# A change to a kernel

A Trainium2 kernel in raw Bass. Each change is traced through the code before it is run; then its result is given, and at the end why.

## The inputs

From the reference program:

~~~python
D_MODEL = 1024
BATCH = 1
SEQ = 256
DEPTH = 1
HEAD_DIM = 64
N_HEADS_A = D_MODEL // (2 * HEAD_DIM)
N_HEADS_B = D_MODEL // (2 * HEAD_DIM)
WIDTH_A = N_HEADS_A * HEAD_DIM
WIDTH_B = N_HEADS_B * HEAD_DIM
MIX_WIDTH = WIDTH_A + WIDTH_B
N_IDX_HEADS = 8
IDX_DIM = 64
TOPK_MAX = 256
D_FF = 2816
N_BUCKETS = 32
MAX_DISTANCE = 128
SPARSE_BLOCK = 32
SB_BLOCK = 128
N_SUBLAYERS = 3
N_MOD = 3 * N_SUBLAYERS
EPS = 1e-6
IN_SIZES = [WIDTH_A, WIDTH_A, WIDTH_A, N_IDX_HEADS * IDX_DIM, IDX_DIM, N_IDX_HEADS,
            WIDTH_B, WIDTH_B, WIDTH_B]
IN_COLS = sum(IN_SIZES)
IN_SPLITS = list(np.cumsum(IN_SIZES)[:-1])
FOURIER_GROUPS = 4
FOURIER_WIDTH = D_MODEL // 2
FOURIER_GROUP_DIM = FOURIER_WIDTH // FOURIER_GROUPS
MLA_HEADS = 8
QK_NOPE_DIM = 64
QK_ROPE_DIM = 32
V_HEAD_DIM = (D_MODEL // 2) // MLA_HEADS
Q_LORA_RANK = 384
KV_LORA_RANK = 256
Q_BLOCK = 128
ROPE_THETA = 10000.0
NORM_EPS = 1e-6
N_ADA = 9
SPLIT_1 = FOURIER_WIDTH
SPLIT_2 = SPLIT_1 + Q_LORA_RANK
def setup_inputs(seed=0):
    out = dict(first_inputs(seed))
    for name, value in second_inputs(seed + 1).items():
        if name != "x":
            out[name + "_2"] = value
    return out
def setup_inputs(seed=0):
    import zlib
    import numpy as np
    out = dict(_drawn_inputs(seed))
    spreads = {}
    factors = {'g_out_a': 5.218,
     'g_out_b': 5.179,
     'ada_b_2': 4.914,
     'ffn1_norm_2': 8.0,
     'mix_norm_2': 8.0,
     'q_norm_2': 8.0,
     'w_q_up_2': 8.0,
     'kv_norm_2': 8.0,
     'w_kv_up_2': 3.713,
     'w_mla_out_2': 3.765,
     'ffn2_norm_2': 55.033,
     'final_norm_2': 8.753}
    for name, (base, spread) in spreads.items():
        noise = np.random.default_rng([zlib.crc32(name.encode()), seed]).standard_normal(out[name].shape)
        drawn = base * np.exp(spread * noise) if base else spread * noise
        out[name] = __import__('jax').numpy.asarray(drawn.astype(out[name].dtype))
    for name, factor in factors.items():
        out[name] = (out[name] * factor).astype(out[name].dtype)
    return out
~~~

## The kernel

This version passes the check below. Parts that the changes do not touch are left out, as marked.

~~~python
from contextlib import ExitStack
import concourse.bass as bass
from concourse import mybir
F32 = mybir.dt.float32
F32R = mybir.dt.float32r
I32 = mybir.dt.int32
ALU = mybir.AluOpType
ACT = mybir.ActivationFunctionType
AX = mybir.AxisListType
P = 128
D = 1024
S = 256
T = S // P
KD = D // P
F = 2816
FC = 256
NC = F // FC
NB = 512
PIECE = 2048
H = 8
DH = 64
Q = 32
CAUSAL = 384
TOPK = 64
# ... lines 25 to 32 left out
SLOT_A, SLOT_B, SLOT_D, SLOT_E = 0, 1, 2, 3
# ... lines 34 to 36 left out
QL, KVL = 384, 256
def program(nc, a, out):
    ctx = ExitStack()
    with ctx:
# ... lines 41 to 46 left out
        nT = sb("nT", [P, KD, S])
# ... lines 48 to 66 left out
        vec_col = sb("vec_col", [P, 2, P])
        mod_col = sb("mod_col", [P, 6, 2, KD])
        c_in = sb("c_in", [P, 2, KD])
        c_act = sb("c_act", [P, 2, KD])
# ... lines 71 to 78 left out
        ps = ctx.enter_context(nc.psum_tensor("ps", [P, 8, NB], F32))
# ... lines 80 to 93 left out
        acc_flat = carve(0, 2 * ADA)
# ... lines 95 to 101 stand in the diff
        gate_folds = vec_rows[:, 1, 2 * Q:4 * Q].rearrange("p (i q) -> p i q", q=Q)
# ... lines 103 to 105 left out
        TQI, TQB, TKB, TKA, TQA = range(5)
# ... lines 107 to 141 left out
        w_used = [sem(f"w_used{s}") for s in range(4)]
# ... lines 143 to 152 left out
        toe_sb = sem("toe_sb")
# ... lines 154 to 160 stand in the diff
        pick_ready = sem("pick_ready")
        folded = sem("folded")
# ... lines 163 to 182 left out
        row_mm, row_silu, row_tr = map(sem, ["row_mm", "row_silu", "row_tr"])
# ... lines 184 to 192 left out
        r_mm, r_out, loga_ready, a_exp, a_masked, ob_mm, ob_out = map(
            sem, ["r_mm", "r_out", "loga_ready", "a_exp", "a_masked", "ob_mm", "ob_out"])
        l_mm, l_out, lmax_ready, p_exp, p_tr, pT_out, oa_mm, oa_out = map(
            sem, ["l_mm", "l_out", "lmax_ready", "p_exp", "p_tr", "pT_out", "oa_mm", "oa_out"])
# ... lines 197 to 200 left out
        trig_arg, trig_done, trig_ready = map(sem, ["trig_arg", "trig_done", "trig_ready"])
        lat_sq, lat_ready, lat_tr, lat_out, lat_hi, lat_lo = map(
            sem, ["lat_sq", "lat_ready", "lat_tr", "lat_out", "lat_hi", "lat_lo"])
        up_out, qk_ready, qk_tr, qkT_out = map(sem, ["up_out", "qk_ready", "qk_tr", "qkT_out"])
        ya_out, yb_out = map(sem, ["ya_out", "yb_out"])
        s_mm, smax_ready, s_exp, s_tr, sT_out, om_mm, om_out = map(
            sem, ["s_mm", "smax_ready", "s_exp", "s_tr", "sT_out", "om_mm", "om_out"])
        omT_mm, omT_out, omT_hi, omT_lo = map(sem, ["omT_mm", "omT_out", "omT_hi", "omT_lo"])
# ... lines 209 to 219 stand in the diff
            "F1": (a["w_ffn_gate"][0, 1], a["w_ffn_up"][0, 1], a["w_ffn_down"][0, 1]),
            "F2": (a["ffn1_w_gate_2"][0], a["ffn1_w_up_2"][0], a["ffn1_w_down_2"][0]),
# ... lines 222 to 225 left out
        ada_steps = {
            "F0": [(w1, 2 * D, 3 * D, 0), (w1, 5 * D, 3 * D, 0)],
            "F1": [(w1, 8 * D, D, 0), (w2, 0, 3 * D, 1)],
# ... lines 229 to 237 stand in the diff
            "F2": [(0, 1, 3, 4), (D, 1, 4, 4)],
            "F2 late": [(ADA, 1, 6, 5), (ADA + D, 1, 7, 5)],
# ... lines 240 to 248 left out
        n_gates = {"F0": 0, "F1": 2, "F2": 4, "F3": 5}
# ... lines 250 to 260 stand in the diff
        w_out = a["w_out"][0].rearrange("(k p) n -> p k n", p=P)
        w_out2 = a["w_out_2"][0].rearrange("(k p) n -> p k n", p=P)
        GROUPS1 = [("vb", 3144), ("qi", 1536), ("qb", 2120), ("kb", 2632), ("ka", 512), ("qa", 0), ("va", 1024)]
        KI = 1
# ... lines 265 to 271 left out
        for stage, after in AFTER.items():
# ... lines 273 to 278 left out
        PAIRS = KD // 2
        TRB = {"F0": 0, "M1": 8, "O1": 16, "F1": 20, "F2": 28, "M2": 36, "O2": 44, "F3": 48}
        def raw(s, n=PIECE):
            return e_raw[:, 0:n] if s == SLOT_E else w_raw[:, s, 0:n]
        def hi(s, n=PIECE):
            return e_hi[:, 0:n] if s == SLOT_E else w_hi[:, s, 0:n]
        def lo(s, n=PIECE):
            return e_lo[:, 0:n] if s == SLOT_E else w_lo[:, s, 0:n]
# ... lines 287 to 293 left out
        def gate_up(f, half, c):
            first = isinstance(c, int) and c == 0
            if half:
                if first:
                    return FIRST_B[f], B0[f] if FIRST_B[f] == SLOT_B else D0[f]
                return SLOT_B, c + (B0[f] if FIRST_B[f] == SLOT_B else B0[f] - 1)
            if first:
                return SLOT_E, STAGES.index(f)
            return SLOT_A, c + (A0[f] - 1)
# ... lines 303 to 306 left out
        def piece2(name):
            i = ORDER2.index(name)
# ... lines 309 to 321 stand in the diff
        OUT0 = {"F0": 0, "M1": 3, "F1": 5, "F2": 8, "M2": 11, "F3": 13}
# ... lines 323 to 339 left out
        def _(sp):
# ... lines 341 to 346 left out
            def load(s, use, parts):
                raw_free(s, use)
                for dst, src in parts:
                    sp.dma_start(dst, src).then_inc(raw_loaded[s], 16)
            def load_k4(s, use, src, k0, c0, n, nk=4):
                dst = raw(s, nk * n).rearrange("p (k n) -> p k n", n=n)
                m = nk // 2
                load(s, use, [(dst[:, 0:m], src[:, k0:k0 + m, c0:c0 + n]),
                              (dst[:, m:nk], src[:, k0 + m:k0 + nk, c0:c0 + n])])
            def load_gu(f, half, c):
                wg, wu, _ = ffn_w[f]
                s, use = gate_up(f, half, c)
                dst = raw(s).rearrange("p (k g n) -> p k g n", g=2, n=FC)
                raw_free(s, use)
                for g, w in enumerate((wg, wu)):
                    src = w.rearrange("(k p) n -> p k n", p=P)[:, 4 * half:4 * half + 4, bass.ds(c * FC, FC)]
                    sp.dma_start(dst[:, :, g, :], src).then_inc(raw_loaded[s], 16)
            def load_down(f, c):
                s, use = down_piece(f, c)
                src = ffn_w[f][2].rearrange("(c p) n -> p c n", p=P)
                dst = raw(s).rearrange("p (k n) -> p k n", n=D)
# ... lines 368 to 371 left out
            def load_ada(f, half, j):
# ... lines 373 to 375 left out
                src = w.rearrange("(p j) n -> p j n", j=KD)
                wait(sp, ada_done[half], j + n_ada[f])
                settle(j)
                sp.dma_start(ada_raw[:, half, 0:n], src[:, bass.ds(j, 1), c0:c0 + n].rearrange("p a n -> p (a n)")
                             if not isinstance(j, int) else src[:, j, c0:c0 + n]).then_inc(ada_loaded[half], 16)
            def ffn_loads(f, next_e, next_b):
                if f != "F0":
# ... lines 383 to 390 stand in the diff
                    load_ada(f, 0, c - 1)
# ... lines 392 to 412 left out
            sp.dma_start(c_in[:, 0, :], a["c"].rearrange("a (p j) -> (a p) j", j=KD)).then_inc(c_loaded, 16)
            sp.dma_start(c_in[:, 1, :], a["c_2"].rearrange("a (p j) -> (a p) j", j=KD)).then_inc(c_loaded, 16)
            sp.dma_start(rel_in[0:BUCKETS, :], a["rel_bias"]).then_inc(rel_loaded, 16)
            sp.dma_start(onehot[0:BUCKETS, :], a["onehot"]).then_inc(rel_loaded, 16)
# ... lines 417 to 434 stand in the diff
            sp.dma_start(toe_dram.rearrange("(p n) -> p n", p=P), toe_bc.rearrange("p h n -> p (h n)"))\
# ... lines 436 to 438 left out
            def load2(name):
# ... lines 440 to 444 left out
                elif what == "q_up":
                    dst = raw(s, 3 * QL).rearrange("p (k n) -> p k n", n=QL)
                    src = a["w_q_up_2"][0].rearrange("(k p) n -> p k n", p=P)[:, :, h * QL:(h + 1) * QL]
# ... lines 448 to 450 left out
                else:
# ... lines 452 to 477 stand in the diff
            sp.dma_start(dft[:], a["dft_s"].rearrange("(k p) n -> p k n", p=P)).then_inc(dft_loaded, 16)
            sp.dma_start(dftd[:], a["dft_d"].rearrange("p (k n) -> p k n", n=P)).then_inc(dft_loaded, 16)
            wkv = a["w_kv_up_2"][0].rearrange("(k p) n -> p k n", p=P)
            dst = raw(SLOT_D).rearrange("p (k n) -> p k n", n=D)
# ... lines 482 to 569 left out
        def _(act):
            copy = lambda o, i: act.activation(o, i, ACT.Copy)
            def split_hi(s, use, n=PIECE):
                act.wait_ge(raw_loaded[s], use * 32 + 32)
                wait(act, w_used[s], use)
                copy(hi(s, n), raw(s, n)).then_inc(hi_ready[s], 1)
# ... lines 576 to 582 left out
            def norm_hi(f, t, pairs):
                for j in pairs:
                    act.wait_ge(n_ready, 2 * (TRB[f] + PAIRS * t + j + 1))
                    cols = slice(t * P, (t + 1) * P)
                    copy(nT_hi[:, 2 * j:2 * j + 2, cols], nT[:, 2 * j:2 * j + 2, cols]).then_inc(n_hi, 1)
# ... lines 588 to 592 left out
            def boundary(stage, then=lambda: None):
# ... lines 594 to 598 left out
                    output_squares(stage, 1)
# ... lines 600 to 608 stand in the diff
                i = FFN.index(f) * NC
                split_hi(*down_piece(f, c - 1))
                if isinstance(c, int) and c == 1:
                    act.wait_ge(row_tr, FFN.index(f) + 1)
# ... lines 613 to 623 left out
                if not (isinstance(c, int) and c == NC - 1):
# ... lines 625 to 631 stand in the diff
            def ffn(f, next_e=None, next_b=None, n=PIECE):
# ... lines 633 to 671 left out
            def transposed_group(g, i):
                used(act, piece1(0, g))
                for b in range(2):
                    copy(qkT[:, i, 2 * b:2 * b + 2, :],
                         ps[:, 2 * (g % 2) + b, :].rearrange("p (k n) -> p k n", n=S)).then_inc(grp_out, 1)
            def row_group(g, i):
                used(act, piece1(0, g))
                for t in range(T):
                    copy(v_row[:, i, t, :], ps[:, 2 * (g % 2) + t, :]).then_inc(grp_out, 1)
            def out_squares(half, i):
                for t in range(T):
# ... lines 683 to 685 left out
            split_hi(*ki_piece, KD * 72)
# ... lines 687 to 732 stand in the diff
            for h in range(H):
# ... lines 734 to 738 left out
                copy(e_sb[:, h, :], ps[:, 6 + h % 2, 0:CAUSAL]).then_inc(pT_out, 1)
# ... lines 740 to 845 left out
        def _(dve):
            steps = [0]
            def link(ins):
                steps[0] += 1
                ins.then_inc(dve_step, 1)
                dve.wait_ge(dve_step, steps[0])
            def split_lo(s, use, n=PIECE):
                dve.wait_ge(hi_ready[s], use + 1)
                dve.tensor_tensor(lo(s, n), raw(s, n), hi(s, n).bitcast(F32), ALU.subtract).then_inc(lo_ready[s], 1)
            def norm_row(f, t):
                rms_ready(dve, f"{f} {t}")
                dve.tensor_scalar(y_row[:, t, :], x_res[:, t, :], stat[:, 8 + t:9 + t], None, ALU.mult).then_inc(y_ready, 1)
            def norm_cols(f, t, pair):
                cols = mod_col[:, NORM[f]]
                dve.wait_ge(n_tr, TRB[f] + PAIRS * t + pair + 1)
                for i in range(2):
                    k = 2 * pair + i
                    dve.tensor_scalar(nT[:, k, t * P:(t + 1) * P], ps[:, norm_bank(f, t, pair), i * P:(i + 1) * P],
                                      cols[:, 0, k:k + 1], cols[:, 1, k:k + 1], ALU.mult, ALU.add).then_inc(n_ready, 1)
            def norm_lo(f, t, pair):
                k, c = slice(2 * pair, 2 * pair + 2), slice(t * P, (t + 1) * P)
                dve.wait_ge(n_hi, TRB[f] + PAIRS * t + pair + 1)
                dve.tensor_tensor(nT_lo[:, k, c], nT[:, k, c], nT_hi[:, k, c].bitcast(F32), ALU.subtract).then_inc(n_lo, 1)
            def fold(acc, at, dst):
                return dve.tensor_reduce(dst, acc[:, at:at + D].rearrange("p (r q) -> p r q", q=Q), AX.X, ALU.add,
                                         apply_transpose=True)
            def fold_all(group):
                f = group.split()[0]
                for half in range(len(ada_steps[f])):
                    dve.wait_ge(ada_done[half], n_ada[f] + KD)
                for i, (at, *_) in enumerate(fold_cols.get(group, [])):
                    last = fold(acc_flat, at, folds[:, i, :])
                for i in fold_gates.get(group, []):
                    last = fold(acc_flat, gates[f][i][0], gate_folds[:, i, :])
                last.then_inc(folded, 1)
# ... lines 881 to 970 left out
            def updated(stage, t):
                if stage in POST:
                    rms_ready(dve, f"post {stage} {t}")
                    dve.scalar_tensor_tensor(x_res[:, t, :], y_row[:, t, :], stat[:, 10 + t:11 + t], x_res[:, t, :],
                                             ALU.mult, ALU.add).then_inc(h_done, 1)
                else:
# ... lines 977 to 987 stand in the diff
                    updated(stage, 1)
                    return
# ... lines 990 to 1012 stand in the diff
                    dve.tensor_copy(vec_col[:, b, 0:VECS[b]], ps[:, 7, b * P:b * P + VECS[b]]).then_inc(vec_ready, 1)
# ... lines 1014 to 1017 left out
            link(dve.tensor_reduce(pick[:, 0:Q], ident[:].rearrange("p (r q) -> p q r", q=Q), AX.X, ALU.add))
# ... lines 1019 to 1047 stand in the diff
            norm_lo("F0", 0, 1)
            split_lo(*gate_up("F0", 1, 0))
# ... lines 1050 to 1053 left out
            for pair in range(1, PAIRS):
                norm_cols("F0", 1, pair)
                norm_lo("F0", 1, pair - 1)
# ... lines 1057 to 1072 stand in the diff
                    link(dve.scalar_tensor_tensor(ki2[:, t, half * DH:(half + 1) * DH], kw_row[:, t, 0:DH], stat[:, 14 + t:15 + t],
                                                  gki[:], ALU.mult, ALU.mult))
            dve.sem_inc(ki_ready, 1)
# ... lines 1076 to 1083 stand in the diff
                    cols = slice(0, S) if t else slice(S, CAUSAL)
                    w = wi[:, t * H + h:t * H + h + 1]
# ... lines 1086 to 1091 left out
            def topk(first, last):
                for r in range(first, last):
                    for t in (1, 0):
                        cols = slice(0, S) if t else slice(S, CAUSAL)
                        src = score if r == 0 else work
                        dve.max(stat[:, 48 + 8 * t:56 + 8 * t], src[:, cols]).then_inc(top_found, 1)
                    for t in (1, 0):
                        cols = slice(0, S) if t else slice(S, CAUSAL)
                        src = score if r == 0 else work
                        dve.wait_ge(top_found, 2 * r + 2 - t)
# ... lines 1102 to 1135 stand in the diff
                dve.sem_inc(l_out, 1)
# ... lines 1137 to 1140 left out
                dve.sem_inc(lmax_ready, 1)
# ... lines 1142 to 1148 stand in the diff
                link(dve.tensor_scalar(v, v, stat[:, 12 + t:13 + t], None, ALU.mult))
# ... lines 1150 to 1355 left out
        def _(pe):
# ... lines 1357 to 1360 left out
            def weights(s, use):
                pe.wait_ge(lo_ready[s], use + 1)
# ... lines 1363 to 1427 left out
            def last_downs(f):
                i = FFN.index(f) * NC
                (s0, use0), (s1, use1) = down_piece(f, NC - 2), down_piece(f, NC - 1)
                for t in range(T):
# ... lines 1432 to 1436 left out
                    if t:
                        last.then_inc(w_used[s0], 1)
                    weights(s1, use1)
                    pe.wait_ge(ht_lo, NC + i)
                    for n in range(2):
# ... lines 1442 to 1456 stand in the diff
                    for t in range(T):
                        last = pe.transpose(ps[:, 0, j * S + t * P:j * S + (t + 1) * P], h_act[:, t, j * P:(j + 1) * P], ident[:])
                last.then_inc(row_tr, 1)
            def sum_folds(f):
                pe.wait_ge(folded, FOLDS.index(f) + 1)
                n = len(fold_cols.get(f, []))
                if n:
                    last = pe.matmul(ps[:, fold_bank(f), 0:n * Q], pick,
                                     folds[:, 0:n, :].rearrange("p n r -> p (n r)"), start=True, stop=True)
                for i in fold_gates.get(f, []):
# ... lines 1467 to 1476 stand in the diff
                body(f, NC - 2, end=lambda: sum_folds(f))
# ... lines 1478 to 1488 left out
            for b in range(2):
# ... lines 1490 to 1511 stand in the diff
            def group_half(g, half, first_norm=None):
                s, use = piece1(half, g)
                weights(s, use)
                col_group(s, half, 2 * (g % 2), first_norm, 1 if g >= KI else 0).then_inc(w_used[s], 1)
            def value_half(g, half):
                s, use = piece1(half, g)
                weights(s, use)
                row_group(s, [ps[:, 2 * (g % 2) + t, :] for t in range(T)], NB, None, 4 * half,
# ... lines 1520 to 1541 stand in the diff
            for t in range(T):
# ... lines 1543 to 1548 stand in the diff
            for h in range(H):
# ... lines 1550 to 1552 left out
                k = kiT[DH * (h % 2):DH * (h % 2) + DH, :]
# ... lines 1554 to 1561 stand in the diff
            group_half(3, 0)
# ... lines 1563 to 1565 left out
            for h in range(H):
# ... lines 1567 to 1572 left out
                pe.matmul(ps[:, 4 + h % 4, S:CAUSAL], k[:, P:S], q[:, P:S], start=True, stop=True,
                          skip_group_check=True).then_inc(z_mm, 1)
# ... lines 1575 to 1579 left out
            for h in range(H):
                if h >= 4:
                    pe.wait_ge(r_out, h - 3)
                else:
                    pe.wait_ge(z_out, h + 5)
                b = ps[:, 4 + h % 4, :]
# ... lines 1586 to 1603 stand in the diff
                o = [ps[:, 2 + t, h * DH:(h + 1) * DH] for t in range(T)]
# ... lines 1605 to 1650 left out
            for t in range(T):
                for n, (s, use) in enumerate((out1[0, 0], out1[0, 1])):
                    weights(s, use)
                    row_group(s, banks[n], NB, None, 0, stop=True, tiles=(t,)).then_inc(w_used[s] if t else out_bank, 1)
            ffn("F1")
            ffn("F2")
            def half2(name, n, banks, first_norm=None):
                s, use = piece2(name)
                h = int(name[-1])
# ... lines 1660 to 1673 stand in the diff
            pe.wait_ge(gate_small, n_gates["F3"])
# ... lines 1675 to 1856 left out
~~~

## The check

Each version is built for the chip and then run in the instruction-level simulator with its race detector on. The run must end, and the outputs must be finite and agree with the reference within bounds. A version can fail by a data race, a semaphore race, a deadlock, NaN or inf, wrong values, a read of memory that it has not written, or a refusal by the build. The simulator fills memory that was never written with NaN and refuses most reads of bytes that still belong to an earlier tile.

## Change 1, to the kernel above

~~~diff
--- before.py
+++ after.py
@@ -95,7 +95,7 @@
         ada_raw = carve(2 * ADA, 2, ADA)
         last_gain = carve(4 * ADA, D)
         e_raw = carve(4 * ADA, PIECE)
-        first_acc = nT[:, 0:D // S, :].rearrange("p k n -> p (k n)")
+        first_acc = nT[:, 0:2 * D // S, :].rearrange("p k n -> p (k n)")
         first_raw = carve(2 * ADA, 3, 2 * D)
         pick = carve(18688, P)
         folds = carve(18688 + P, 4, Q)
@@ -154,7 +154,7 @@
         toe_stored = sem("toe_stored")
         bias_loaded = sem("bias_loaded")
         rel_ready = sem("rel_ready")
-        first_sum, scale_mm = map(sem, ["first_sum", "scale_mm"])
+        first_sum, shift_mm, last_row = map(sem, ["first_sum", "shift_mm", "last_row"])
         first_loaded = [sem(f"first_loaded{s}") for s in range(3)]
         ada_loaded = [sem(f"ada_loaded{s}") for s in range(2)]
         ada_done = [sem(f"ada_done{s}") for s in range(2)]
@@ -209,11 +209,11 @@
         top_found, top_taken, o_ready, ob_ready = map(sem, ["top_found", "top_taken", "o_ready", "ob_ready"])
         SMALL = 16 * 13
         VECS = (104, 101)
-        A0 = {"F0": 0, "M1": NC, "F1": NC + 8, "F2": 2 * NC + 8, "M2": 3 * NC + 8, "F3": 3 * NC + 19}
-        B0 = {"F0": 0, "M1": NC, "F1": NC + 9, "F2": 2 * NC + 8, "M2": 3 * NC + 8, "F3": 3 * NC + 20}
-        D0 = {"F0": 0, "M1": NC - 1, "F1": NC, "F2": 2 * NC, "M2": 3 * NC - 1, "F3": 3 * NC}
+        A0 = {"F0": 0, "M1": NC, "F1": NC + 6, "F2": 2 * NC + 6, "M2": 3 * NC + 6, "F3": 3 * NC + 17}
+        B0 = {"F0": 0, "M1": NC, "F1": NC + 6, "F2": 2 * NC + 6, "M2": 3 * NC + 6, "F3": 3 * NC + 18}
+        D0 = {"F0": 0, "M1": NC - 1, "F1": NC + 5, "F2": 2 * NC + 4, "M2": 3 * NC + 3, "F3": 3 * NC + 4}
         STAGES = ["F0", "M1", "F1", "F2", "M2", "F3"]
-        FIRST_B = {"F0": SLOT_B, "F1": SLOT_D, "F2": SLOT_B, "F3": SLOT_D}
+        FIRST_B = {"F0": SLOT_B, "F1": SLOT_B, "F2": SLOT_B, "F3": SLOT_D}
         FFN = ["F0", "F1", "F2", "F3"]
         ffn_w = {
             "F0": (a["w_ffn_gate"][0, 0], a["w_ffn_up"][0, 0], a["w_ffn_down"][0, 0]),
@@ -229,9 +229,10 @@
             "F2": [(w2, 3 * D, 3 * D, 1), (w2, 6 * D, 2 * D, 1)],
             "F3": [(w2, 8 * D, D, 1)],
         }
-        FOLDS = ["start", "F0", "F0 late", "F1", "F2", "F2 late", "F3"]
+        FOLDS = ["shift", "scale", "F0", "F0 late", "F1", "F2", "F2 late", "F3"]
         fold_cols = {
-            "start": [(0, 0, 0, 0)],
+            "shift": [(0, 0, 0, 0)],
+            "scale": [(0, 0, 1, 0)],
             "F0": [(D, 0, 3, 1), (2 * D, 0, 4, 1)],
             "F0 late": [(4 * D, 0, 6, 2), (5 * D, 0, 7, 2)],
             "F1": [(ADA, 1, 0, 3), (ADA + D, 1, 1, 3)],
@@ -250,11 +251,12 @@
         n_vecs = {"F0": 4, "F1": 7, "F2": 8, "F3": 9}
         gate_uses = {"F0": (0, 1), "M1": (1, 1), "F1": (0, 2), "F2": (0, 3), "M2": (1, 2), "F3": (0, 4)}
         def fold_bank(group):
-            return 1 if group == "start" else (7 if group.endswith("late") else 3)
+            return 1 if group in ("shift", "scale") else (7 if group.endswith("late") else 3)
         def gate_bank(group):
             return 6 if group.endswith("late") else 2
         n_ada = {"F0": 0, "F1": 8, "F2": 16, "F3": 24}
-        FIRST = [(0, 0), (0, 1), (1, 0), (0, 2), (1, 1), (0, 3), (1, 2), (1, 3)]
+        FIRST = [(0, 0), (0, 1), (0, 2), (0, 3), (1, 0), (1, 1), (1, 2), (1, 3)]
+        ON_PE = 2
         gain_at = {1: (0, 80), 2: (0, 88), 3: (1, 72), 4: (1, 80), 5: (1, 88)}
         w_in = a["w_in"][0].rearrange("(k p) n -> p k n", p=P)
         w_in2 = a["w_in_2"][0].rearrange("(k p) n -> p k n", p=P)
@@ -309,13 +311,17 @@
             if i == 0:
                 return SLOT_E, STAGES.index("M2")
             return (SLOT_B, B0["M2"] + i // 2) if i % 2 else (SLOT_A, A0["M2"] + i // 2 - 1)
+        SEQ1 = [(0, 0), (1, 0), "ki"] + [(half, g) for g in range(1, 7) for half in (1, 0)] + ["out 1 0", "out 1 1", "out 0 0", "out 0 1"]
+        SLOTS1 = [SLOT_E, SLOT_B] + [(SLOT_A, SLOT_D, SLOT_B)[i % 3] for i in range(len(SEQ1) - 2)]
+        def seq1(what):
+            i = SEQ1.index(what)
+            s = SLOTS1[i]
+            base = {SLOT_A: A0["M1"], SLOT_B: B0["M1"], SLOT_D: D0["M1"], SLOT_E: STAGES.index("M1")}[s]
+            return s, base + SLOTS1[:i].count(s)
         def piece1(half, g):
-            if half:
-                return SLOT_B, B0["M1"] + g
-            return (SLOT_E, STAGES.index("M1")) if g == 0 else (SLOT_A, A0["M1"] + g - (1 if g < KI else 0))
-        ki_piece = SLOT_A, A0["M1"] + KI - 1
-        out1 = {(1, 0): (SLOT_B, B0["M1"] + 7), (1, 1): (SLOT_D, D0["M1"]),
-                (0, 0): (SLOT_A, A0["M1"] + 7), (0, 1): (SLOT_B, B0["M1"] + 8)}
+            return seq1((half, g))
+        ki_piece = seq1("ki")
+        out1 = {(h, n): seq1(f"out {h} {n}") for h in range(2) for n in range(2)}
         kv_up = SLOT_D, D0["M2"]
         def used(e, piece):
             e.wait_ge(w_used[piece[0]], piece[1] + 1)
@@ -383,8 +389,8 @@
                     load_gu(f, 0, 1)
                 load_gu(f, 1, 1)
                 if f == "F0":
-                    sp.wait_ge(first_sum, 4)
-                    sp.wait_ge(scale_mm, 4)
+                    sp.wait_ge(first_sum, KD - 2)
+                    sp.wait_ge(shift_mm, 2)
                 wait(sp, h_done, 2 * NORM[f])
                 def chunk(c):
                     load_down(f, c - 1)
@@ -417,18 +423,23 @@
             src = w1.rearrange("(p j) n -> p j n", j=KD)
             def load_first(i):
                 if i >= 3:
-                    m, q = FIRST[i - 3]
-                    sp.wait_ge(scale_mm if m else first_sum, q + 1)
+                    j = i - 3
+                    if j in (2, 3):
+                        sp.wait_ge(shift_mm, j - 1)
+                    else:
+                        sp.wait_ge(first_sum, j + 1 if j < 2 else j - 1)
                 m, q = FIRST[i]
-                sp.dma_start(first_raw[:, i % 3, :].rearrange("p (j n) -> p j n", n=D), src[:, 2 * q:2 * q + 2, m * D:(m + 1) * D])\
-                    .then_inc(first_loaded[i % 3], 16)
+                for row in range(2):
+                    sp.dma_start(first_raw[:, i % 3, row * D:(row + 1) * D], src[:, 2 * q + row, m * D:(m + 1) * D])\
+                        .then_inc(last_row if i == KD - 1 and row else first_loaded[i % 3], 16)
             for i in range(3):
                 load_first(i)
             for t in range(T):
                 sp.dma_start(x_res[:, t, :], a["x"][0, t * P:(t + 1) * P, :]).then_inc(x_loaded, 16)
-            for i in range(3, KD):
+            for i in range(3, KD - 1):
                 load_first(i)
             load_gu("F0", 0, 0)
+            load_first(KD - 1)
             load_gu("F0", 1, 0)
             load_gu("F0", 0, 1)
             sp.wait_ge(toe_sb, H)
@@ -452,26 +463,22 @@
                     w = a["w_fourier_out_2" if what == "fourier" else "w_mla_out_2"][0]
                     load_k4(s, use, w.rearrange("(k p) n -> p k n", p=P), 0, h * NB, NB)
             ffn_loads("F0", lambda: group1(0, 0), lambda: group1(0, 1))
+            dst = raw(ki_piece[0], KD * 72).rearrange("p (k n) -> p k n", n=72)
+            load(*ki_piece, [(dst[:, 4 * j:4 * j + 4], w_in[:, 4 * j:4 * j + 4, 2048:2120]) for j in range(2)])
             for i in range(1, len(GROUPS1)):
-                if i == KI:
-                    dst = raw(SLOT_A, KD * 72).rearrange("p (k n) -> p k n", n=72)
-                    load(*ki_piece, [(dst[:, 4 * j:4 * j + 4], w_in[:, 4 * j:4 * j + 4, 2048:2120]) for j in range(2)])
                 for half in (1, 0):
                     group1(i, half)
-                if i == KI:
-                    load_k4(*out1[1, 1], w_out, 4, NB, NB)
                 if i == KI + 1:
                     sp.wait_ge(n_lo, TRB["M1"] + 2 * PAIRS)
                     pitch = H * CAUSAL
                     for h in range(H):
                         skew = bass.AP(toe_dram.tensor, toe_dram.offset + h * CAUSAL + P - 1, [[pitch - 1, P], [1, S]])
                         sp.dma_start(bias[:, h, :], skew).then_inc(bias_loaded, 16)
-            load_k4(*out1[1, 0], w_out, 4, 0, NB)
-            load_k4(*out1[0, 0], w_out, 0, 0, NB)
-            load_k4(*out1[0, 1], w_out, 0, NB, NB)
-            load_gu("F1", 1, 0)
+            for h, n in ((1, 0), (1, 1), (0, 0), (0, 1)):
+                load_k4(*out1[h, n], w_out, 4 * h, n * NB, NB)
             sp.wait_ge(oa_mm, 1)
             load_gu("F1", 0, 0)
+            load_gu("F1", 1, 0)
             ffn_loads("F1", lambda: load_gu("F2", 0, 0), lambda: load_gu("F2", 1, 0))
             ffn_loads("F2", lambda: load2("q 0"), lambda: load2("q 1"))
             sp.wait_ge(h_done, 2 * NORM["M2"])
@@ -600,9 +607,9 @@
                 if f == "end":
                     norm_square(f, 1)
                     return
-                norm_hi(f, 0, range(3))
+                norm_hi(f, 0, range(1))
                 norm_square(f, 1)
-                norm_hi(f, 0, range(3, PAIRS))
+                norm_hi(f, 0, range(1, PAIRS))
                 then()
                 norm_hi(f, 1, range(PAIRS))
             def body(f, c, extra=None):
@@ -625,7 +632,7 @@
                     split_hi(*gate_up(f, 1, c + 1))
             def row_silu_out(f):
                 i = FFN.index(f)
-                act.wait_ge(row_mm, i + 1)
+                act.wait_ge(row_mm, STAGES.index(f) + 1)
                 act.activation(sil[:, 0, :], ps[:, 0, 0:FC], ACT.Silu).then_inc(row_silu, 1)
                 used(act, gate_up(f, 1, 0))
                 act.activation(sil[:, 1, :], ps[:, 1, 0:FC], ACT.Silu).then_inc(silu_done, 1)
@@ -687,46 +694,47 @@
             split_hi(*piece1(1, 1))
             row_group(0, 1)
             split_hi(*piece1(0, 1))
-            split_hi(*out1[1, 1])
             split_hi(*piece1(1, 2))
+            split_hi(*piece1(0, 2))
             transposed_group(1, TQI)
-            split_hi(*piece1(0, 2))
+            split_hi(*piece1(1, 3))
             for h in range(H):
                 act.wait_ge(idx_mm, h + 1)
                 if h >= 4:
                     act.wait_ge(idx_acc, 2 * (h - 3))
                 act.activation(relu[:, h % 4, :], ps[:, 4 + h % 4, 0:CAUSAL], ACT.Relu).then_inc(idx_relu, 1)
-            split_hi(*piece1(1, 3))
+            split_hi(*piece1(0, 3))
             transposed_group(2, TQB)
-            split_hi(*piece1(0, 3))
             split_hi(*piece1(1, 4))
+            split_hi(*piece1(0, 4))
             transposed_group(3, TKB)
+            split_hi(*piece1(1, 5))
+            split_hi(*piece1(0, 5))
             for h in range(H):
                 act.wait_ge(z_mm, h + 1)
                 act.activation(z_sb[:, h, :], ps[:, 4 + h % 4, 0:CAUSAL], ACT.Copy, scale=DH ** -0.5).then_inc(z_out, 1)
-            split_hi(*piece1(0, 4))
             act.wait_ge(z_out, H)
             act.activation(e_sb[:], z_sb[:], ACT.Abs).then_inc(z_ln, 1)
             act.wait_ge(z_ln, 1)
             act.activation(e_sb[:], e_sb[:], ACT.Exp, scale=-1.0).then_inc(z_ln, 1)
-            split_hi(*piece1(1, 5))
             act.wait_ge(z_ln, 2)
             act.activation(e_sb[:], e_sb[:], ACT.Ln, bias=1.0).then_inc(z_ln, 1)
             transposed_group(4, TKA)
-            split_hi(*piece1(0, 5))
             split_hi(*piece1(1, 6))
+            split_hi(*piece1(0, 6))
             transposed_group(5, TQA)
-            split_hi(*piece1(0, 6))
+            split_hi(*out1[1, 0])
             act.wait_ge(loga_ready, 1)
             act.activation(z_sb[:], z_sb[:], ACT.Exp).then_inc(a_exp, 1)
             for h in range(H):
+                if h == 4:
+                    split_hi(*out1[1, 1])
                 for t in range(T):
                     act.wait_ge(lmax_ready, h + 1)
                     cols = slice(0, S) if t else slice(S, CAUSAL)
                     act.activation(u_sb[:, h, cols], u_sb[:, h, cols], ACT.Exp,
                                    bias=stat[:, 16 + 2 * h + t:17 + 2 * h + t],
                                    accum_out=trig[:, 0, t, h:h + 1]).then_inc(p_exp, 1)
-            split_hi(*out1[1, 0])
             act.wait_ge(ob_out, T)
             out_squares(1, 0)
             row_group(6, 0)
@@ -977,11 +985,11 @@
                     dve.tensor_tensor(x_res[:, t, :], x_res[:, t, :], y_row[:, t, :], ALU.add).then_inc(h_done, 1)
             def boundary(stage, next_b=None):
                 f = AFTER[stage]
+                if next_b:
+                    split_lo(*next_b)
                 gated(stage, 0, 0)
                 link(gated(stage, 0, 1))
                 updated(stage, 0)
-                if next_b:
-                    split_lo(*next_b)
                 gated(stage, 1, 0)
                 if f == "end":
                     link(gated(stage, 1, 1))
@@ -990,23 +998,19 @@
                 norm_row(f, 0)
                 link(gated(stage, 1, 1))
                 norm_cols(f, 0, 0)
-                norm_cols(f, 0, 1)
+                updated(stage, 1)
                 norm_lo(f, 0, 0)
-                norm_lo(f, 0, 1)
-                norm_cols(f, 0, 2)
-                updated(stage, 1)
-                norm_lo(f, 0, 2)
+                for pair in (1, 2):
+                    norm_cols(f, 0, pair)
+                    norm_lo(f, 0, pair)
+                norm_row(f, 1)
                 norm_cols(f, 0, 3)
                 norm_lo(f, 0, 3)
-                norm_row(f, 1)
                 norm_cols(f, 1, 0)
-                norm_cols(f, 1, 1)
-                norm_lo(f, 1, 0)
-                norm_cols(f, 1, 2)
-                norm_lo(f, 1, 1)
-                norm_cols(f, 1, 3)
-                norm_lo(f, 1, 2)
-                norm_lo(f, 1, 3)
+                for pair in range(1, PAIRS):
+                    norm_cols(f, 1, pair)
+                    norm_lo(f, 1, pair - 1)
+                norm_lo(f, 1, PAIRS - 1)
             def vectors():
                 dve.wait_ge(vec_tr, 1)
                 for b in range(2):
@@ -1019,29 +1023,42 @@
             dve.tensor_copy(pick[:, Q:P].rearrange("p (r q) -> p r q", q=Q),
                             pick[:, 0:Q].rearrange("p (o q) -> p o q", o=1).broadcast_to([P, P // Q - 1, Q])).then_inc(pick_ready, 1)
             dve.wait_ge(c_ready, 1)
-            for i, (m, q) in enumerate(FIRST):
-                if m:
-                    continue
-                dve.wait_ge(first_loaded[i % 3], 16 * (i // 3 + 1))
-                if q == 0:
-                    link(dve.tensor_scalar(first_acc, first_raw[:, i % 3, 0:D], c_act[:, 0, 0:1], None, ALU.mult))
-                else:
-                    dve.wait_ge(first_sum, q)
-                    link(dve.scalar_tensor_tensor(first_acc, first_raw[:, i % 3, 0:D], c_act[:, 0, 2 * q:2 * q + 1], first_acc,
-                                                  ALU.mult, ALU.add))
-                dve.scalar_tensor_tensor(first_acc, first_raw[:, i % 3, D:2 * D], c_act[:, 0, 2 * q + 1:2 * q + 2], first_acc,
-                                         ALU.mult, ALU.add).then_inc(first_sum, 1)
-                if q == 2:
-                    vectors()
-                    for t in range(T):
-                        norm_row("F0", t)
-            dve.wait_ge(first_sum, 4)
+            def first_piece(i, acc):
+                m, q = FIRST[i]
+                done = i if i < 2 else i - 2
+                for row in range(2):
+                    if i == KD - 1 and row:
+                        dve.wait_ge(last_row, 16)
+                    else:
+                        dve.wait_ge(first_loaded[i % 3], 32 * (i // 3) + 16 * (row + 1))
+                    src, c = first_raw[:, i % 3, row * D:(row + 1) * D], c_act[:, 0, 2 * q + row:2 * q + row + 1]
+                    if q == 0 and row == 0:
+                        link(dve.tensor_scalar(acc, src, c, None, ALU.mult))
+                        continue
+                    if row == 0:
+                        dve.wait_ge(first_sum, done)
+                    last = dve.scalar_tensor_tensor(acc, src, c, acc, ALU.mult, ALU.add)
+                    if row == 0:
+                        link(last)
+                last.then_inc(first_sum, 1)
+            first_piece(0, first_acc[:, 0:D])
+            first_piece(1, first_acc[:, 0:D])
+            dve.wait_ge(first_sum, 2)
             fold(first_acc, 0, folds[:, 0, :]).then_inc(folded, 1)
-            mods_out("start")
+            vectors()
+            for t in range(T):
+                norm_row("F0", t)
+            first_piece(4, first_acc[:, D:2 * D])
+            mods_out("shift")
+            dve.wait_ge(shift_mm, 2)
+            link(dve.tensor_tensor(mod_col[:, 0, 1, :], ps[:, 0, 0:KD], mod_col[:, 0, 1, :], ALU.add))
+            first_piece(5, first_acc[:, D:2 * D])
+            first_piece(6, first_acc[:, D:2 * D])
             split_lo(*gate_up("F0", 0, 0))
-            dve.wait_ge(scale_mm, 4)
-            link(dve.tensor_tensor(mod_col[:, 0, 0, :], ps[:, 0, 0:KD], vec_col[:, 0, KD:2 * KD], ALU.add))
-            link(dve.scalar_tensor_tensor(mod_col[:, 0, 0, :], mod_col[:, 0, 0, :], 1.0, vec_col[:, 0, 72:72 + KD], ALU.add, ALU.mult))
+            first_piece(7, first_acc[:, D:2 * D])
+            dve.wait_ge(first_sum, KD - 2)
+            fold(first_acc, D, folds[:, 0, :]).then_inc(folded, 1)
+            mods_out("scale")
             norm_cols("F0", 0, 0)
             norm_cols("F0", 0, 1)
             norm_lo("F0", 0, 0)
@@ -1057,16 +1074,17 @@
             norm_lo("F0", 1, PAIRS - 1)
             ffn("F0", piece1(0, 0))
             boundary("F0", piece1(1, 0))
-            fold_all("F0 late")
             split_lo(*ki_piece, KD * 72)
             split_lo(*piece1(1, 1))
+            fold_all("F0 late")
+            split_lo(*piece1(0, 1))
             used(dve, ki_piece)
             for t in range(T):
                 link(dve.tensor_copy(kw_row[:, t, :], ps[:, 4 + t, 0:72]))
                 link(dve.tensor_scalar(wi[:, t * H:(t + 1) * H], kw_row[:, t, 64:72], (H * DH) ** -0.5, None, ALU.mult))
             link(dve.scalar_tensor_tensor(ki2[:, :, 0:DH], kw_row[:, :, 0:DH], 1.0 / DH, kw_row[:, :, 0:DH], ALU.mult, ALU.mult))
             dve.tensor_reduce(stat[:, 12:14], ki2[:, :, 0:DH], AX.X, ALU.add).then_inc(ki_sq, 1)
-            split_lo(*piece1(0, 1))
+            split_lo(*piece1(1, 2))
             rms_ready(dve, "index keys")
             for t in range(T):
                 for half in range(2):
@@ -1076,8 +1094,8 @@
             dve.wait_ge(ki_tr, 1)
             dve.tensor_copy(kiT[:], ps[:, 4, 0:S]).then_inc(kiT_ready, 1)
             outs("F0 late")
-            split_lo(*out1[1, 1])
-            split_lo(*piece1(1, 2))
+            split_lo(*piece1(0, 2))
+            split_lo(*piece1(1, 3))
             for h in range(H):
                 dve.wait_ge(idx_relu, h + 1)
                 for t in (1, 0):
@@ -1102,34 +1120,34 @@
                         dve.match_replace(out=work[:, cols], in_to_replace=stat[:, 48 + 8 * t:56 + 8 * t],
                                           in_values=src[:, cols], imm_value=DONE).then_inc(top_taken, 1)
                     dve.wait_ge(top_taken, 2 * r + 2)
-            split_lo(*piece1(0, 2))
+            split_lo(*piece1(0, 3))
             dve.wait_ge(score_causal, 1)
-            topk(0, 3)
-            split_lo(*piece1(1, 3))
-            topk(3, 6)
-            split_lo(*piece1(0, 3))
-            topk(6, TOPK // 8)
+            topk(0, 2)
+            split_lo(*piece1(1, 4))
+            topk(2, 5)
+            split_lo(*piece1(0, 4))
+            topk(5, TOPK // 8)
             dve.tensor_scalar(work[:], work[:], DONE, OFF, ALU.not_equal, ALU.mult).then_inc(sel_ready, 1)
-            split_lo(*piece1(1, 4))
+            split_lo(*piece1(1, 5))
             dve.wait_ge(bias_loaded, 16 * H)
             dve.wait_ge(mask_ready, 1)
             for cols, src in ((slice(0, S), bias[:, :, :]), (slice(S, CAUSAL), bias[:, :, P:S])):
                 w = work[:, cols]
                 n = w.shape[1]
                 link(dve.tensor_tensor(u_sb[:, :, cols], src, w.rearrange("p (o n) -> p o n", o=1).broadcast_to([P, H, n]), ALU.add))
-            split_lo(*piece1(0, 4))
-            split_lo(*piece1(1, 5))
+            split_lo(*piece1(0, 5))
             dve.wait_ge(z_ln, 3)
             dve.scalar_tensor_tensor(e_sb[:], z_sb[:], 0.0, e_sb[:], ALU.max, ALU.add).then_inc(u_ready, 1)
-            split_lo(*piece1(0, 5))
             split_lo(*piece1(1, 6))
+            split_lo(*piece1(0, 6))
             for h in range(H):
                 dve.wait_ge(r_mm, h + 1)
                 dve.tensor_tensor(z_sb[:, h, :], z_sb[:, h, :], ps[:, 4 + h % 4, 0:CAUSAL], ALU.subtract).then_inc(r_out, 1)
             dve.wait_ge(r_out, H)
             dve.tensor_scalar(z_sb[:], z_sb[:], 0.0, None, ALU.min).then_inc(loga_ready, 1)
-            split_lo(*piece1(0, 6))
             for h in range(H):
+                if h == 4:
+                    split_lo(*out1[1, 0])
                 dve.wait_ge(l_mm, h + 1)
                 link(dve.scalar_tensor_tensor(u_sb[:, h, :], ps[:, 4 + h % 4, 0:CAUSAL], DH ** -0.5, u_sb[:, h, :],
                                               ALU.mult, ALU.add))
@@ -1142,7 +1160,7 @@
             for t in range(T):
                 dve.wait_ge(ob_mm, 1)
                 dve.tensor_copy(y_row[:, t, NB:2 * NB], ps[:, 2 + t, :]).then_inc(ob_out, 1)
-            split_lo(*out1[1, 0])
+            split_lo(*out1[1, 1])
             rms_ready(dve, "M1 out b")
             for t in range(T):
                 v = y_row[:, t, NB:2 * NB]
@@ -1442,15 +1460,19 @@
                         for j in range(2):
                             last = down_tile(s1, nT_hi, nT_lo, t, j, n, False, j == 1)
                         last.then_inc(w_used[s1] if t and n else out_bank, 1)
-            def first_rows(f, t):
-                for half in range(2):
-                    s, use = gate_up(f, half, 0)
-                    weights(s, use)
-                    last = row_group(s, [ps[:, 0, :], ps[:, 1, :]], NB, f, 4 * half, start=(half == 0), stop=(half == 1), tiles=(t,))
-                    if t:
-                        last.then_inc(w_used[s], 1)
-                if t == 0:
-                    last.then_inc(row_mm, 1)
+            def first_rows(f, pieces, n, banks):
+                for t in range(T):
+                    if f != "F0" and t == 0:
+                        norm_transposes(f, t)
+                    for half, (s, use) in enumerate(pieces):
+                        weights(s, use)
+                        last = row_group(s, [ps[:, b, 0:n] for b in banks], n, f, 4 * half, start=(half == 0), stop=(half == 1), tiles=(t,))
+                        if t:
+                            last.then_inc(w_used[s], 1)
+                        elif half == 0:
+                            norm_transposes(f, 1)
+                    if t == 0:
+                        last.then_inc(row_mm, 1)
             def row_transposes(f):
                 pe.wait_ge(h_ready, NC * FFN.index(f) + 1)
                 for j in range(2):
@@ -1467,10 +1489,7 @@
                     last = pe.matmul(ps[0:Q, gate_bank(f), i * Q:(i + 1) * Q], gate_folds[:, i, :], pick[:, 0:Q], start=True, stop=True)
                 last.then_inc(fold_mm, 1)
             def ffn(f):
-                for t in range(T):
-                    if f != "F0" or t:
-                        norm_transposes(f, t)
-                    first_rows(f, t)
+                first_rows(f, [gate_up(f, half, 0) for half in range(2)], NB, (0, 1))
                 body(f, 1, mid=lambda: row_transposes(f))
                 with pe.Fori(2, NC - 2) as c:
                     body(f, c)
@@ -1490,22 +1509,23 @@
                 last = pe.transpose(ps[:, 7, b * P:b * P + VECS[b]], vec_rows[0:VECS[b], b, :], ident[0:VECS[b], 0:VECS[b]])
             last.then_inc(vec_tr, 1)
             pe.wait_ge(vec_ready, 2)
-            def scale_piece(q):
-                i = FIRST.index((1, q))
-                pe.wait_ge(first_loaded[i % 3], 16 * (i // 3 + 1))
+            def shift_piece(i):
+                m, q = FIRST[i]
+                pe.wait_ge(first_loaded[i % 3], 32 * (i // 3 + 1))
                 for row in range(2):
                     for k in range(KD):
                         at = row * D + k * P
                         last = pe.matmul(ps[:, 0, k:k + 1], first_raw[:, i % 3, at:at + P], c_act[:, 0, 2 * q + row:2 * q + row + 1],
-                                         start=(q == 0 and row == 0 and k == 0), stop=(q == 3 and row == 1), skip_group_check=True)
-                last.then_inc(scale_mm, 1)
+                                         start=(i == ON_PE and row == 0 and k == 0), stop=(i == ON_PE + 1 and row == 1),
+                                         skip_group_check=True)
+                last.then_inc(shift_mm, 1)
             pe.wait_ge(c_ready, 1)
-            for q in range(3):
-                scale_piece(q)
+            shift_piece(2)
+            shift_piece(3)
+            pe.wait_ge(pick_ready, 1)
+            sum_folds("shift")
             norm_transposes("F0", 0)
-            pe.wait_ge(pick_ready, 1)
-            sum_folds("start")
-            scale_piece(3)
+            sum_folds("scale")
             ffn("F0")
             def group_free(g):
                 wait(pe, grp_out, 2 * (g - 1))
@@ -1520,22 +1540,14 @@
                           start=(half == 1), stop=(half == 0)).then_inc(w_used[s], 1)
             def head(i, h):
                 return qkT[DH * (h % 2):DH * (h % 2) + DH, i, h // 2, :]
-            for t in range(T):
-                norm_transposes("M1", t)
-                order = (0, 1) if t == 0 else (1, 0)
-                for n, half in enumerate(order):
-                    s, use = piece1(half, 0)
-                    weights(s, use)
-                    last = row_group(s, [ps[:, b, :] for b in range(T)], NB, "M1", 4 * half, start=(n == 0), stop=(n == 1), tiles=(t,))
-                    if t:
-                        last.then_inc(w_used[s], 1)
+            first_rows("M1", [piece1(half, 0) for half in range(2)], NB, (0, 1))
             weights(*ki_piece)
             for k in range(KD):
                 for t in range(T):
                     last = mm3(ps[:, 4 + t, 0:72], nT_hi[:, k, t * P:(t + 1) * P], nT_lo[:, k, t * P:(t + 1) * P],
-                               hi(SLOT_A)[:, k * 72:(k + 1) * 72], lo(SLOT_A)[:, k * 72:(k + 1) * 72],
+                               hi(ki_piece[0])[:, k * 72:(k + 1) * 72], lo(ki_piece[0])[:, k * 72:(k + 1) * 72],
                                start=(k == 0), stop=(k == KD - 1))
-            last.then_inc(w_used[SLOT_A], 1)
+            last.then_inc(w_used[ki_piece[0]], 1)
             sum_folds("F0 late")
             group_half(1, 1)
             pe.wait_ge(ki_ready, 1)
@@ -1543,6 +1555,8 @@
                 last = pe.transpose(ps[:, 4, t * P:(t + 1) * P], ki2[:, t, :], ident[:])
             last.then_inc(ki_tr, 1)
             group_half(1, 0)
+            group_free(2)
+            group_half(2, 1)
             pe.wait_ge(kiT_ready, 1)
             pe.wait_ge(gate_small, n_gates["F1"])
             pe.wait_ge(grp_out, 4)
@@ -1554,8 +1568,6 @@
                 pe.matmul(ps[:, 4 + h % 4, 0:S], q[:, P:S], k, start=True, stop=True, skip_group_check=True)
                 pe.matmul(ps[:, 4 + h % 4, S:CAUSAL], q[:, 0:P], k[:, 0:P], start=True, stop=True,
                           skip_group_check=True).then_inc(idx_mm, 1)
-            group_free(2)
-            group_half(2, 1)
             group_half(2, 0)
             group_free(3)
             group_half(3, 1)
@@ -1586,18 +1598,21 @@
                 pe.matmul(b[:, 0:CAUSAL], tri[:], e_sb[:, h, :], start=True, stop=False, skip_group_check=True)
                 pe.matmul(b[:, P:S], ones[:], e_sb[:, h, S:CAUSAL], start=False, stop=True,
                           skip_group_check=True).then_inc(r_mm, 1)
+            def logits(heads):
+                for h in heads:
+                    if h >= 4:
+                        pe.wait_ge(l_out, h - 3)
+                    else:
+                        pe.wait_ge(r_out, h + 5)
+                    q, k = head(TQA, h), head(TKA, h)
+                    pe.matmul(ps[:, 4 + h % 4, 0:S], q[:, P:S], k, start=True, stop=True, skip_group_check=True)
+                    pe.matmul(ps[:, 4 + h % 4, S:CAUSAL], q[:, 0:P], k[:, 0:P], start=True, stop=True,
+                              skip_group_check=True).then_inc(l_mm, 1)
             pe.wait_ge(grp_out, 12)
-            for h in range(H):
-                if h >= 4:
-                    pe.wait_ge(l_out, h - 3)
-                else:
-                    pe.wait_ge(r_out, h + 5)
-                q, k = head(TQA, h), head(TKA, h)
-                pe.matmul(ps[:, 4 + h % 4, 0:S], q[:, P:S], k, start=True, stop=True, skip_group_check=True)
-                pe.matmul(ps[:, 4 + h % 4, S:CAUSAL], q[:, 0:P], k[:, 0:P], start=True, stop=True,
-                          skip_group_check=True).then_inc(l_mm, 1)
+            logits(range(4))
             group_free(6)
             value_half(6, 1)
+            logits(range(4, H))
             pe.wait_ge(a_masked, 2)
             for h in range(H):
                 v = [v_row[:, 1, s, h * DH:(h + 1) * DH] for s in range(2)]
@@ -1660,14 +1675,7 @@
                 weights(s, use)
                 row_group(s, [ps[:, b, 0:n] for b in banks], n, first_norm, 4 * h, start=(h == 0), stop=(h == 1))\
                     .then_inc(w_used[s], 1)
-            for t in range(T):
-                norm_transposes("M2", t)
-                for h in range(2):
-                    s, use = piece2(f"q {h}")
-                    weights(s, use)
-                    last = row_group(s, [ps[:, b, 0:QL] for b in range(T)], QL, "M2", 4 * h, start=(h == 0), stop=(h == 1), tiles=(t,))
-                    if t:
-                        last.then_inc(w_used[s], 1)
+            first_rows("M2", [piece2(f"q {h}") for h in range(2)], QL, (0, 1))
             sum_folds("F2 late")
             for h in range(2):
                 half2(f"kv {h}", KVL + ROPE, (2, 3))
~~~

### Trace

1. Diff inventory.
   - `first_acc`: `nT` chunks 0..3 become 0..7.
   - Semaphores: `scale_mm` out, `shift_mm` and `last_row` in.
   - `A0/B0/D0/FIRST_B`: renumbered. `FOLDS`, `fold_cols`, `fold_bank`: "start" becomes "shift" and "scale". `FIRST`: reordered.
   - `SEQ1/SLOTS1/seq1`: M1 pieces rotate over A, D, B.
   - SP: two DMAs per first piece, new load order.
   - ACT: `norm_hi` ranges, `row_mm` count, split order.
   - DVE: `boundary` order, `first_piece`, the shift add into `mod_col`, split order.
   - PE: `first_rows` shared by FFNs, M1 and M2 (banks 0, 1); `shift_piece` (bank 0); `group_half(2, 1)` earlier; `logits` divided around `value_half(6, 1)`.

2. `first_acc`: 2*D//S = 8 chunks of 256 make 2048 columns, which fill `nT`. The scale half occupies chunks 4..7. `norm_cols("F0", 0, 2)` overwrites them only after `mods_out("scale")`, whose input comes from the completed fold. The body of `mods_out` is left out, but its result depends on that fold reaching PE.

3. `first_sum`: pieces 0 and 1 give 1 and 2; pieces 4, 5, 6, 7 give 3, 4, 5, 6. Their `done` waits are 2, 3, 4, 5. The fold and `ffn_loads` wait for KD-2 = 6. SP reloads piece 3 after sum 1, piece 4 after sum 2, piece 5 after `shift_mm` 1, piece 6 after `shift_mm` 2, and piece 7 after sum 3. Each names the previous reader of slot i%3, so reuse is ordered.

4. `first_loaded`: each of pieces 0..6 puts two 16-increments on one semaphore. PE waits for both: `32 * (i // 3 + 1)`. DVE waits row by row, for piece 0 at 16 and then 32. Can row 1 help satisfy row 0's wait of 16? The two DMAs are issued without a wait between them. The Trainium skill's DMA page says that DMAs through the same engines are not ordered and that two in flight on one semaphore can fill each other's count. On the chip, row 0's wait is therefore weak. Piece 7 avoids this: `first_loaded[1]` reaches 80 from row 0 alone, and `last_row` covers row 1. Whether the detector treats same-queue increments as interchangeable cannot be read here. This stays an open hazard that may be reported as a semaphore race.

5. Shift in PSUM: `shift_piece(2)` has `start` at row 0, k = 0 only, clearing bank 0's bits. The other columns overwrite first and accumulate later, in one queue. DVE waits `shift_mm` 2 before reading `ps[:, 0, 0:KD]`, with one PSUM operand. PE rewrites bank 0 in `first_rows`, which needs normalized columns produced after that read. Both shift pieces are read before slots 2 and 0 are reloaded.

6. `folds[:, 0, :]` is reused for scale. Its second write follows `mods_out("shift")` and the `shift_mm` wait. The read by `sum_folds("shift")` must precede the former's result, through `fold_mm`; that wait line is left out.

7. Slots: `SEQ1` has 3 + 12 + 4 = 19 entries. After E and B, 17 rotating entries give A 6, D 6 and B 5. Totals are E 1, A 6, B 6+1-1 = 6, D 6.
   - A: 11 + 6 = 17 = NC+6.
   - B: 11 + 6 = 17 = NC+6.
   - D: 10 + 6 = 16 = NC+5.
   F1 with `FIRST_B` = B consumes 11 A, 11 B and 10 D, giving 28, 28 and 26, as written for F2. F2 gives 39, 39 and 36. M2 gives A 50, B 51 and D 37, which match `A0/B0/D0["F3"]`. The load order follows `SEQ1`, ending D14, B16, A16, D15, and then F1's B17.

8. Normalization order: in `boundary`, `updated(stage, 1)` precedes `norm_lo(f, 0, 0)`. ACT's `norm_hi(f, 0, range(1))` needs only `norm_cols(f, 0, 0)`, and the following `norm_square(f, 1)` needs the update. DVE then waits for pair 1's hi, produced afterwards. PE's half 0 needs pairs 0 and 1, and `norm_transposes(f, 1)` comes after it. No cycle appears in the printed lines. Moving `split_lo(*next_b)` forward needs ACT's hi before that boundary; the ACT call is left out.

9. `row_mm`: increments follow stages F0, M1, F1, F2, M2, F3, matching `STAGES.index(f) + 1`.

10. `first_rows("M1", ...)`. Pieces are half 0 on E and half 1 on B, for both tiles. The list `[ps[:, b, 0:n] for b in banks]` is indexed by tile, so tile 0 accumulates in bank 0 and tile 1 in bank 1.
    - t = 0: half 0 starts bank 0, half 1 stops it, then `row_mm`.
    - t = 1: half 0 starts bank 1 and increments `w_used[SLOT_E]`; half 1 then accumulates and stops bank 1 and increments `w_used[SLOT_B]`.
    The removed M1 loop had `order = (0, 1) if t == 0 else (1, 0)`, so E was formerly released by the final matmul into bank 1.

11. Who reads bank 1? ACT's `row_group(0, 1)` does `used(act, piece1(0, g))`, hence E at use 1: `w_used[E] >= 2`. It then copies `ps[:, 0, :]` and `ps[:, 1, :]` to `v_row`. That value is reached after half 0 of tile 1. Do the preceding ACT waits cover half 1? `split_hi(*ki_piece)` waits for A at 11, and `split_hi(*piece1(1, 1))` for D at 10, both reached in F0. The first wait for B at 12 is in `split_hi(*piece1(0, 1))`, after `row_group(0, 1)`. Raw loads for A11 and D10 do not follow B11's use either. `row_mm` for M1 marks tile 0 only.

12. So ACT may read bank 1 while PE is still running half 1 into it. With KD/2 = 4 chunks and split operands, many 512-column matmuls remain after E's increment. The Trainium skill's PSUM page makes a PE write and a ScalarE read of the same bank and quadrant a collision, and the value would lack half the contraction. No printed edge orders this pair.

13. Sibling uses: in the FFNs, `row_silu_out` waits `used(act, gate_up(f, 1, 0))`, the half released last, so the same order is sound there. The M2 loop already ran 0 then 1. `value_half(6, 1)` precedes half 0, so `row_group(6, 0)` waits for the last half.

14. Remaining places: `group_half(2, 1)` follows `group_free(2)`, grp_out 2, and its A12 piece is split by ACT before `transposed_group(1, TQI)`. The ACT order there does not depend on group 2. `logits(range(4))` runs before `value_half(6, 1)`. DVE takes `split_lo(*piece1(1, 6))` and then `(0, 6)` before its r loop, and ACT's hi for (0, 6) needs A14, used by group 5. `out 1 0` on D14 needs D13, also group 5. No cycle shows.

15. Weighing: two places lack an edge. The row-wise DMA waits come first in time, but their report depends on how same-queue increments are treated. The M1 bank 1 read has no ordering wait on any schedule, since E's release moved ahead of the final accumulation. The forecast is a data race between PE's half 1 matmuls and ACT's copy of `ps[:, 1, :]`, with a semaphore race at `first_loaded` as the alternative.

Verdict before the run: it fails with a data race (chance of passing: 5 in 100).

### Result

The version failed with a semaphore race.

~~~text
SemaphoreRace: DVE (I-1691) waits for semaphore $133 first_loaded0 >= 16, which can be met by SP (I-58) (incremented it to 16) and also by SP (I-59) (incremented it to 32): on hardware the wait may pass after either.
~~~

## Trying a fix

Step 4 found it: DVE's row 0 wait, `first_loaded0 >= 16`, can be met by I-58 or I-59, piece 0's two loads. Pieces sharing a count need both increments; piece 7 does not. Steps 10 to 12's missing bank 1 edge also gets a wait on half 1.

~~~diff
--- before.py
+++ after.py
@@ -684,4 +684,5 @@
             def row_group(g, i):
                 used(act, piece1(0, g))
+                used(act, piece1(1, g))
                 for t in range(T):
                     copy(v_row[:, i, t, :], ps[:, 2 * (g % 2) + t, :]).then_inc(grp_out, 1)
@@ -1031,5 +1032,5 @@
                         dve.wait_ge(last_row, 16)
                     else:
-                        dve.wait_ge(first_loaded[i % 3], 32 * (i // 3) + 16 * (row + 1))
+                        dve.wait_ge(first_loaded[i % 3], 32 * (i // 3) + (16 if i == KD - 1 else 32))
                     src, c = first_raw[:, i % 3, row * D:(row + 1) * D], c_act[:, 0, 2 * q + row:2 * q + row + 1]
                     if q == 0 and row == 0:
~~~

Pieces 0 to 6 now wait for 32, 64 or 96, both rows included, and each slot's next load follows the wait. Piece 7 keeps 80 plus `last_row`. ACT's bank 1 copy waits for B to reach 12, which the following split needs anyway, so no cycle is added. The main risk is a fault in left-out lines: `mods_out` ordering before the shift add, or the earlier `split_lo(*next_b)`. Chance of passing: 77 in 100.

The patched version passed the check.

The passing run shows no race on the first-piece loads in the patched version, which was not run on a chip. The patch cures that fault: DVE counts both rows before either is read, except in piece 7, whose row 1 has its own semaphore. It gives up starting row 0 while row 1 is still landing, for pieces 0, 1, 4, 5 and 6. Piece 7 keeps that overlap. No run tested the added bank 1 wait alone, so its need rests on the code.

## Why change 1 failed

With DMAs in flight on one semaphore, a wait for at least a count is safe from a DMA's increment that it did not count only if that increment is ordered after the wait or after the counted ones. Row 1's was ordered after neither. The Trainium skill's DMA page leaves completion between DMAs unordered, so a chip could multiply by a row not fully landed (not run on a chip). Before the change, one DMA with one increment brought both rows.

The trace in hindsight. Step 4 asked the right question, "Can row 1 help satisfy row 0's wait of 16?", and cited the right rule, then left the case open on whether the detector treats "same-queue increments as interchangeable". Step 15 ranked it below bank 1, although it had noted that it comes first in time. The printed check lists a semaphore race among the failures, and nothing orders the two increments. With the rule that step 4 cited, that was enough to forecast a semaphore race.

Step 3 has a slip without consequence. Piece 4 makes no `done` wait, since its row 0 takes the `q == 0 and row == 0` branch and its `continue`. DVE has already waited for `first_sum` 2 before the fold.

The second fault, in steps 10 to 12, stands by the code, though the failing run stopped without reporting it. Before the change, tile 1's order `(1, 0)` made half 0 the last release, so waiting for half 0 was enough. The patched version's `row_group` also waits for half 1's release.

To carry over. When one DMA is split into several on the same semaphore, check every wait for less than the full sum against all increments that may then be in flight. Sharing the issuing queue does not order their completions, so such a wait is a semaphore race unless each increment that it does not count is ordered after the wait or after the increments that it counts.
